# A change to a kernel

A Trainium2 kernel in Tile. Each change is traced through the code before it is run; then its result is given, and at the end why.

## The inputs

From the reference program:

~~~python
D_MODEL = 1024
BATCH = 1
SEQ = 256
DEPTH = 1
GLA_HEADS = 4
GLA_DK = D_MODEL // 2
GLA_DV = D_MODEL
GLA_DKH = GLA_DK // GLA_HEADS
GLA_DVH = GLA_DV // GLA_HEADS
GATE_RANK = 16
GATE_TAU = 16.0
CHUNK = 64
CONV_DIM = D_MODEL
CONV_WIDTH = 3
IN_SIZES = (GLA_DK, GLA_DK, GLA_DV, GATE_RANK, GLA_DV, CONV_DIM, CONV_DIM, CONV_DIM, D_MODEL, D_MODEL)
IN_COLS = sum(IN_SIZES)
IN_SPLITS = tuple(int(s) for s in np.cumsum(IN_SIZES)[:-1])
N_GROUPS = 8
EXPERTS_PER_GROUP = 8
N_EXPERTS = N_GROUPS * EXPERTS_PER_GROUP
TOP_K = 2
D_EXPERT = D_MODEL // 2
MOE_BLOCK = 256
EPS = 1e-6
kernel_name = "hybrid_gla_shortconv_hiermoe_adaln"
_drawn_inputs = setup_inputs
def setup_inputs(seed: int = 0) -> dict:
    key = jax.random.key(seed)
    ks = jax.random.split(key, 24)
    D, L = D_MODEL, DEPTH
    def nrm(k, shape, scale):
        return jax.random.normal(k, shape, jnp.float32) * scale
    return {
        "x": nrm(ks[0], (BATCH, SEQ, D), 1.0),
        "c": nrm(ks[1], (BATCH, D), 1.0),
        "mod_w": nrm(ks[2], (L, D, 6 * D), 0.5 * D ** -0.5),
        "mod_b": nrm(ks[3], (L, 6 * D), 0.02),
        "norm1_g": 1.0 + nrm(ks[4], (L, D), 0.02),
        "w_in": nrm(ks[5], (L, D, IN_COLS), D ** -0.5),
        "gate_w2": nrm(ks[6], (L, GATE_RANK, GLA_DK), GATE_RANK ** -0.5),
        "gate_b": nrm(ks[7], (L, GLA_DK), 0.1),
        "gla_norm_g": 1.0 + nrm(ks[8], (L, GLA_DV), 0.02),
        "conv_w": nrm(ks[9], (L, CONV_WIDTH, CONV_DIM), CONV_WIDTH ** -0.5),
        "w_gla_out": nrm(ks[10], (L, GLA_DV, D), GLA_DV ** -0.5),
        "w_conv_out": nrm(ks[11], (L, CONV_DIM, D), CONV_DIM ** -0.5),
        "w_out": nrm(ks[12], (L, D, D), D ** -0.5),
        "norm2_g": 1.0 + nrm(ks[13], (L, D), 0.02),
        "router_group_w": nrm(ks[14], (L, D, N_GROUPS), D ** -0.5),
        "router_group_b": nrm(ks[15], (L, N_GROUPS), 0.01),
        "router_expert_w": nrm(ks[16], (L, D, N_EXPERTS), D ** -0.5),
        "router_expert_b": nrm(ks[17], (L, N_EXPERTS), 0.01),
        "expert_w1": nrm(ks[18], (L, N_EXPERTS, D, D_EXPERT), D ** -0.5),
        "expert_w3": nrm(ks[19], (L, N_EXPERTS, D, D_EXPERT), D ** -0.5),
        "expert_w2": nrm(ks[20], (L, N_EXPERTS, D_EXPERT, D), D_EXPERT ** -0.5),
        "final_norm_g": 1.0 + nrm(ks[21], (D,), 0.02),
    }
def setup_inputs(seed=0):
    import zlib
    import numpy as np
    out = dict(_drawn_inputs(seed))
    spreads = {}
    factors = {'norm1_g': 5.977,
     'gate_w2': 3.72,
     'gate_b': 8.0,
     'gla_norm_g': 64.0,
     'norm2_g': 24.999,
     'router_group_b': 64.0,
     'router_expert_b': 64.0,
     'final_norm_g': 7.704}
    for name, (base, spread) in spreads.items():
        noise = np.random.default_rng([zlib.crc32(name.encode()), seed]).standard_normal(out[name].shape)
        drawn = base * np.exp(spread * noise) if base else spread * noise
        out[name] = __import__('jax').numpy.asarray(drawn.astype(out[name].dtype))
    for name, factor in factors.items():
        out[name] = (out[name] * factor).astype(out[name].dtype)
    return out
~~~

## The kernel

This version passes the check below. Parts that the changes do not touch are left out, as marked.

~~~python
from contextlib import ExitStack
import concourse.bass as bass
import concourse.tile as tile
from concourse import mybir
from concourse._compat import with_exitstack
F32 = mybir.dt.float32
F32R = mybir.dt.float32r
BF = mybir.dt.bfloat16
I32 = mybir.dt.int32
U32 = mybir.dt.uint32
AF = mybir.ActivationFunctionType
OP = mybir.AluOpType
AX = mybir.AxisListType
D = 1024
KT = 8
TOK = 256
TT = 2
H = 4
NE = 64
CAP = 32
EPG = 4
NGRP = NE // EPG
NU = 12
NOV = 15
EPS = 1e-6
CB, CN1, CN2, CGG, CCW, CGB, NCOL = 0, 48, 56, 64, 72, 96, 100
class Stream:
    def __init__(self, nc, pool, ring, blocks, units):
        self.nc, self.pool, self.ring, self.blocks, self.units = nc, pool, ring, blocks, units
        self.nb, self.at, self.left = 0, {}, [0] * (ring.shape[1] // 4)
        self.tiles, self.tags, self.n = {}, {}, 0
    def bfree(self, i):
        if self.nb < len(self.blocks):
            key, src = self.blocks[self.nb]
            self.nb += 1
            self.at[key] = i
            self.nc.sync.dma_start(self.ring[:, i], src)
            return
        self.left[i // 4] += 1
        if self.left[i // 4] == 4:
            self.free(i // 4)
    def block(self, *key):
        return self.ring[:, self.at[key]]
    def bdone(self, *key):
        self.bfree(self.at.pop(key))
    def slot(self, tag):
        if isinstance(tag, int):
            return self.ring[:, 4 * tag:4 * tag + 4].rearrange("p a b -> p (a b)")
        return self.pool.tile([128, 4096], F32, name="unit", tag=tag)
    def free(self, tag):
        if self.n == len(self.units):
            return
        key, pieces = self.units[self.n]
        self.n += 1
        t = self.slot(tag)
        self.tiles[key], self.tags[key] = t, tag
        for dst, src in pieces:
            self.nc.sync.dma_start(dst(t), src)
    def done(self, key, keep=False):
        tag = self.tags.pop(key)
        del self.tiles[key]
        if not keep:
            self.free(tag)
        return tag
@with_exitstack
def trunk_kernel(ctx: ExitStack, tc: tile.TileContext, xT: bass.AP, c: bass.AP, modw: bass.AP,
# ... lines 67 to 69 left out
    V, S, T, G = nc.vector, nc.scalar, nc.tensor, nc.gpsimd
    sm = ctx.enter_context(tc.tile_pool(name="sm", bufs=1))
    big = ctx.enter_context(tc.tile_pool(name="big", bufs=1))
    pm = ctx.enter_context(tc.tile_pool(name="pm", bufs=1, space=bass.MemoryType.PSUM))
    pz_cm = tc.tile_pool(name="pz", bufs=1, space=bass.MemoryType.PSUM)
    pz = pz_cm.__enter__()
    ctx.enter_context(tc.manual_schedule())
    rot = {"m": 0, "z": 0}
    mring = [0, 1]
    def mt(*shape):
        i = mring[rot["m"] % len(mring)]
        rot["m"] += 1
        return pm.tile([128, *(shape or (512,))], F32, name="m", tag=f"M{i}")
    def zt(*shape):
        i = rot["z"] % 4
        rot["z"] += 1
        return pz.tile([128, *(shape or (2, TOK))], F32, name="z", tag=f"Z{i}")
    def bcast_rows(ap, n):
        return bass.AP(tensor=ap.tensor, offset=ap.offset, ap=[[0, 128], [1, n]])
    def fl(t):
        return t.rearrange("p a b -> p (a b)")
    worder = ["v0", "v1", "q", "k", "r0", "r1", "c0", "c1", "h0", "h1", "b0", "b1",
              "a0", "a1", "g0", "g1", "A0", "A1", "C0", "C1", "O0", "O1"]
    wpos = {n: i for i, n in enumerate(worder)}
    items = [("vA", "v0", i) for i in range(4)] + [("qA", "q", 0), ("qA", "q", 1)]
    items += [("vB", "v1", i) for i in range(4)] + [("qB", "q", 2), ("qB", "q", 3)]
    for n in worder[3:]:
        items += [(n[0], n, i) for i in range(4)]
    mods = [10, 11, 12, 13, 14, *range(21, 33), 40, 42, 43, 45, 46, 47, 48, 49, 50, 51, 53, 54, 55, 56, 58]
    assert len(mods) == 32
    mod_at = {b: (4 + n // 4, n % 4) for n, b in enumerate(mods)}
    blocks = []
    for j in range(len(items) + 3):
        if j < len(items):
            kind, n, i = items[j]
            if kind[0] == "v":
                o = 2 * (kind == "vB")
                blocks += [(("m", o, i), modw[o, :, 1024 * i:1024 * i + 1024]),
                           (("m", o + 1, i), modw[o + 1, :, 1024 * i:1024 * i + 1024])]
            blocks.append((("w", n, i), win[wpos[n], :, 1024 * i:1024 * i + 1024]))
        if j - 3 in mod_at:
            m, i = mod_at[j - 3]
            blocks.append((("m", m, i), modw[m, :, 1024 * i:1024 * i + 1024]))
    units = []
    last = NGRP - 1
    for g in range(NGRP):
        for u in range(NU):
            if g < last or u < KT:
                units.append((("e", g, u), [(lambda t: t, ew[g, u])]))
                continue
            hh, fp = (u - KT) // 2, (u - KT) % 2
            pieces = []
            for i in range(2):
                f = KT + 2 * fp + i
                src = ew[g, f].rearrange("p (j d) -> p j d", j=EPG)[:, :, 512 * hh:512 * hh + 512]
                pieces.append((lambda t, i=i: t[:, 2048 * i:2048 * i + 2048].rearrange("p (j d) -> p j d", j=EPG),
                               src))
            units.append((("e", g, u), pieces))
    ring = big.tile([128, 16, 1024], F32, name="ring", tag="R")
    st = Stream(nc, big, ring, blocks, units)
    def unit(*u):
        return st.tiles[u].rearrange("p (b k) -> p b k", b=4)
    xt = big.tile([128, 4, 1024], F32, name="xt", tag="T5")
    cB, scr = xt[:, 2], xt[:, 3]
    xres = xt[:, 0:2].rearrange("p a (k t) -> p (a k) t", t=TOK)
    for i in range(2):
        nc.sync.dma_start(xres[:, 4 * i:4 * i + 4], xT[:, 4 * i:4 * i + 4])
    nc.sync.dma_start(cB, bcast_rows(c, D))
    colt = sm.tile([128, NCOL], F32, name="colt")
    S.dma_start(colt, cols)
    e11 = big.tile([128, 4096], F32, name="e11", tag="T11")
    smask = e11[:, 0:1024]
# ... lines 142 to 145 left out
    gt2 = sm.tile([128, 1024], F32, name="gt")
    wrt = gt2[:, 0:576].rearrange("p (k e) -> p k e", k=KT)
    rbt = gt2[:, 576:648]
    for i in range(16):
        st.bfree(i)
    G.iota(jp, pattern=[[1, 128]], base=0, channel_multiplier=-1)
    onesf = sm.tile([128, 128], F32, name="onesf")
    V.memset(onesf, 1.0)
    epsc = sm.tile([128, 1], F32, name="epsc")
    V.memset(epsc, EPS)
    onec = onesf[:, 0:1]
    ident = sm.tile([128, 128], F32, name="ident")
    V.tensor_scalar(ident, jp, 0.0, None, op0=OP.is_equal)
    cmask = sm.tile([128, 128], I32, name="cmask")
    V.tensor_scalar(cmask, jp, 0.0, None, op0=OP.is_ge)
    V.memset(cmask[0:64, 64:128], 0)
    tri = sm.tile([128, 128], BF, name="tri")
    V.tensor_scalar(tri, jp, 0.0, None, op0=OP.is_gt)
    onesb = sm.tile([128, 128], BF, name="onesb")
    V.memset(onesb, 1.0)
    io = sm.tile([128, 128], F32, name="io")
    G.iota(io, pattern=[[1, 128]], base=0, channel_multiplier=0, allow_small_or_imprecise_dtypes=True)
    iog = sm.tile([128, NGRP + 4], F32, name="iog")
# ... lines 169 to 172 left out
    P1 = sm.tile([128, 2, TT, 128], F32, name="P1")
# ... lines 174 to 176 left out
    scr2 = sm.tile([128, 256], F32, name="scr2")
    modc = sm.tile([128, 48], F32, name="modc")
    dum = sm.tile([128, 1], F32, name="dum")
    def mod_blk(i, b):
        V.scalar_tensor_tensor(scr, st.block("m", i, b), 1.0, cB, op0=OP.mult, op1=OP.mult,
                               accum_out=modc[:, 4 * i + b:4 * i + b + 1])
        st.bdone("m", i, b)
    def mod_add(i):
        s = slice(4 * i, 4 * i + 4)
        V.tensor_add(modc[:, s], modc[:, s], colt[:, CB + 4 * i:CB + 4 * i + 4])
    tmp = big.tile([128, 2, KT, TOK], F32, name="tmp", tag="T8")
    xnt, hf = tmp[:, 0], tmp[:, 1]
    A1 = sm.tile([128, KT], F32, name="A1")
    hhl = big.tile([128, 2, KT, TOK], F32R, name="hhl", tag="T4")
    hl = (hhl[:, 0], hhl[:, 1])
    b1 = sm.tile([128, KT], F32, name="b1")
    def xnorm(k):
        V.tensor_mul(xnt[:, k], xres[:, k], rstd1)
    def h_mod(k):
        i, b = k // 4, k % 4
        if k > 0:
            mod_blk(2 * i, b)
            mod_blk(2 * i + 1, b)
        S.activation(A1[:, k:k + 1], modc[:, 8 * i + b:8 * i + b + 1], AF.Identity,
                     scale=colt[:, CN1 + k:CN1 + k + 1], bias=b1[:, k:k + 1])
        sh = modc[:, 8 * i + 4 + b:8 * i + 5 + b]
        S.activation(sh, sh, AF.Identity, bias=colt[:, CB + 8 * i + 4 + b:CB + 8 * i + 5 + b])
        S.activation(hf[:, k], xnt[:, k], AF.Identity, scale=A1[:, k:k + 1], bias=sh)
        S.copy(hl[0][:, k], hf[:, k])
    def h_lo(k):
        V.tensor_sub(hl[1][:, k], hf[:, k], hl[0][:, k].bitcast(F32))
    V.tensor_mul(xnt[:, 0:4], xres[:, 0:4], xres[:, 0:4])
    S.activation(xnt[:, 4:8], xres[:, 4:8], AF.Square)
    S.activation(cB, cB, AF.Silu)
    S.activation(dum, epsc, AF.Sqrt)
    for n in (4, 2, 1):
        V.tensor_add(xnt[:, 0:n], xnt[:, 0:n], xnt[:, n:2 * n])
    ps = mt(2, 256)
    for tt in range(TT):
        T.matmul(ps[:, tt, 0:1], xnt[:, 0, 128 * tt:128 * tt + 128], onec, start=True, stop=True)
    rc = sm.tile([128, TT], F32, name="rc")
    S.activation(rc, ps[:, :, 0], AF.Sqrt, bias=epsc, scale=1.0 / D)
    for i in range(2):
        V.tensor_scalar(b1[:, 4 * i:4 * i + 4], colt[:, CB + 8 * i:CB + 8 * i + 4], 1.0, None, op0=OP.add)
    V.tensor_mul(b1, b1, colt[:, CN1:CN1 + 8])
    mod_blk(0, 0)
    V.reciprocal(rc, rc)
    pr1 = mt()
    for tt in range(TT):
        T.transpose(pr1[:, 128 * tt:128 * tt + 128], rc[:, tt:tt + 1].to_broadcast([128, 128]), ident)
    rstd1 = pr1[:, :TOK]
    mod_blk(1, 0)
    xnorm(0)
    P = {}
    for b, (kind, n, i) in enumerate(items):
        P.setdefault(n if kind[0] not in "vq" else kind, b)
    sp = {}
    def split_h(b):
        if b >= len(items):
            return
        kind, n, i = items[b]
        if b % 2 == 0:
            sp[b // 2] = big.tile([128, 2, 2, 1024], F32R, name="sp", tag=f"T{6 + b // 2 % 2}")
        S.copy(sp[b // 2][:, b % 2, 0], st.block("w", n, i))
    def split_l(b):
        if b >= len(items):
            return
        kind, n, i = items[b]
        t = sp[b // 2][:, b % 2]
        V.tensor_sub(t[:, 1], st.block("w", n, i), t[:, 0].bitcast(F32))
        st.bdone("w", n, i)
    PASSES = ((0, 0), (0, 1), (1, 0))
    def mm_blk(b, ps, rhs, k0=0, k1=KT, clear=True):
        t = sp[b // 2][:, b % 2].rearrange("p s (k m) -> p s k m", k=KT)
        for k in range(k0, k1):
            for n, (ws, rs) in enumerate(PASSES):
                T.matmul(ps, t[:, ws, k], rhs[rs][:, k], start=(clear and k == 0 and n == 0),
                         stop=(k == KT - 1 and n == 2), skip_group_check=True)
    def mm_q(b, kind, i, pq):
        t = sp[b // 2][:, b % 2].rearrange("p s (j k m) -> p s j k m", j=2, k=4)
        for j in range(2):
            for k in range(4):
                for n, (ws, rs) in enumerate(PASSES):
                    T.matmul(pq[i % 2][:, j], t[:, ws, j, k], hl[rs][:, k + 4 * (i // 2)],
                             start=(kind == "qA" and j == 0 and k == 0 and n == 0),
                             stop=(kind == "qB" and j == 1 and k == 3 and n == 2), skip_group_check=True)
    def mm_v(b, kk, pv):
        t = sp[b // 2][:, b % 2]
        for tt in range(TT):
            for n, (ws, rs) in enumerate(PASSES):
                for hh in range(2):
                    T.matmul(pv[tt][hh], hl[rs][:, kk, 128 * tt:128 * tt + 128],
                             t[:, ws, 512 * hh:512 * hh + 512],
                             start=(kk == 0 and n == 0), stop=(kk == 7 and n == 2))
    def prep(b):
        kind, n, i = items[b]
        k = 4 * (kind == "vB") + i
        if kind[0] == "v":
            h_mod(k)
        if b > 0:
            split_l(b - 1)
        split_h(b)
        if kind[0] == "v":
            if k < KT - 1:
                xnorm(k + 1)
            h_lo(k)
    def small_loads():
        S.dma_start(wgt, wgd)
        S.dma_start(gw2t, gw2)
    def late_loads():
        S.dma_start(wrt, wr)
        S.dma_start(rbt, bcast_rows(rb, 72))
    L = {}
    ga = big.tile([128, 4, H, TOK], F32, name="ga", tag="T9")
    gb = big.tile([128, 4, H, TOK], F32, name="gb", tag="T10")
    la, bb, eb, enb = (ga[:, i] for i in range(4))
    ekb, qt, kt_, ks = (gb[:, i] for i in range(4))
    decay = sm.tile([128, H, 4], F32, name="decay")
    b4 = bb.rearrange("p h (c t) -> p (h c) t", t=64)
    def gate0():
        ps = mt()
        for k in range(KT):
            j = k % 4
            T.matmul(ps[32 * j:32 * j + 32, :TOK], wgt[:, k], hf[:, k], start=(k < 4), stop=(k >= 4))
        L["pg"] = ps
    def gate0b():
        S.copy(gdt, L["pg"][:, :TOK])
    def gate1(i):
        ps = mt(2, TOK)
        for j in range(2):
            h = 2 * i + j
            T.matmul(ps[:, j], gw2t[:, 128 * h:128 * h + 128], gdt, start=True, stop=True)
        L["pg", i] = ps
    def gate1b():
        for h in range(H):
            S.activation(la[:, h], L["pg", h // 2][:, h % 2], AF.Identity, bias=colt[:, CGB + h:CGB + h + 1])
    def gate2():
        S.activation(bb, la, AF.Abs)
        S.activation(bb, bb, AF.Exp, scale=-1.0)
    def gate3():
        S.activation(bb, bb, AF.Ln, bias=onec)
    def gate4():
        V.scalar_tensor_tensor(la, la, 0.0, bb, op0=OP.min, op1=OP.subtract)
        V.tensor_tensor_scan(fl(bb), smask, fl(la), 0.0, op0=OP.mult, op1=OP.add)
    def gate5():
        S.activation(eb, bb, AF.Exp, scale=1.0 / 16)
    def gate6():
        V.tensor_sub(ekb.rearrange("p h (c t) -> p (h c) t", t=64),
                     b4[:, :, 63:64].to_broadcast([128, 16, 64]), b4)
        S.activation(enb, bb, AF.Exp, scale=-1.0 / 16)
    def gate7():
        V.tensor_copy(decay, eb.rearrange("p h (c t) -> p h c t", t=64)[:, :, :, 63])
        S.activation(ekb, ekb, AF.Exp, scale=1.0 / 16)
    def gla_setup():
        g2 = big.tile([128, 4, 1024], F32, name="gc", tag="T11")
        L["kst"] = g2[:, 0].rearrange("p (t d) -> p t d", t=2)
        L["at"] = g2[:, 1].rearrange("p (t h i) -> p t h i", t=2, h=H)
        for ch, i in ((1, 2), (2, 3), (3, 0)):
            L["S", ch] = g2[:, i].rearrange("p (h d) -> p h d", h=H)
        G.memset(g2[:, 1], 0.0)
    def gla_kst():
        L["pk"] = []
        for tt in range(TT):
            ps = mt(H, 128)
            for h in range(H):
                T.transpose(ps[:, h], ks[:, h, 128 * tt:128 * tt + 128], ident)
            L["pk"].append(ps)
    def gla_kst2():
        for tt in range(TT):
            S.copy(L["kst"][:, tt], fl(L["pk"][tt]))
    def gla_attn():
        L["pa"] = []
        for tt in range(TT):
            s = slice(128 * tt, 128 * tt + 128)
            ps = mt(H, 128)
            for h in range(H):
                T.matmul(ps[:, h], kt_[:, h, s], qt[:, h, s], start=True, stop=True)
            L["pa"].append(ps)
    def gla_attn2(tt):
        V.copy_predicated(L["at"][:, tt], cmask[:, None, :].to_broadcast([128, H, 128]), L["pa"][tt])
    def gla_state(ch):
        tt, r = ch // 2, slice(64 * (ch % 2), 64 * (ch % 2) + 64)
        L["ps"] = []
        for hp in range(2):
            ps = mt(2, 256)
            for j in range(2):
                h = 2 * hp + j
                T.matmul(ps[:, j], L["kst"][r, tt, 128 * h:128 * h + 128],
                         L["v"][r, tt, 256 * h:256 * h + 256], start=True, stop=True)
            L["ps"].append(ps)
    def gla_state2(ch):
        new = L["S", ch + 1]
        for h in range(H):
            if ch == 0:
                S.copy(new[:, h], L["ps"][h // 2][:, h % 2])
            else:
                V.scalar_tensor_tensor(new[:, h], L["S", ch][:, h], decay[:, h, ch:ch + 1],
                                       L["ps"][h // 2][:, h % 2], op0=OP.mult, op1=OP.add)
    def gla_o(h):
        ps = mt(2, TOK)
        vt = L["v"]
        for a in range(2):
            f = 256 * h + 128 * a
            for tt in range(TT):
                s = slice(128 * tt, 128 * tt + 128)
                T.matmul(ps[:, a, s], vt[:, tt, f:f + 128], L["at"][:, tt, h],
                         start=(a == 0 and tt == 0), stop=False, skip_group_check=True)
            for ch in range(1, 4):
                s = slice(64 * ch, 64 * ch + 64)
                T.matmul(ps[:, a, s], L["S", ch][:, h, 128 * a:128 * a + 128], qt[:, h, s],
                         start=False, stop=(a == 1 and ch == 3), skip_group_check=True)
        L["po", h] = ps
    def gla_o2(h):
        S.copy(L["o"][:, 2 * h:2 * h + 2], L["po", h])
        S.activation(L["osq"][:, 2 * h:2 * h + 2], L["po", h], AF.Square)
    def gla_ss():
        ps = mt()
        for a in range(2):
            for h in range(H):
                T.matmul(ps[32 * h:32 * h + 32, :TOK], onesf[:, :32], L["osq"][:, 2 * h + a],
                         start=(a == 0), stop=(a == 1))
        L["pr"] = ps
    def gla_ss2():
        S.activation(scr2, L["pr"][:, :TOK], AF.Sqrt, bias=epsc, scale=1.0 / 256)
    def gla_ss3():
        V.reciprocal(scr2, scr2)
    def gla_ss4():
        L["rso"] = []
        for h in range(H):
            if h % 2 == 0:
                L["rso"].append(mt(2, TOK))
            T.matmul(L["rso"][h // 2][:, h % 2], P1[:, h // 2, h % 2], scr2, start=True, stop=True)
    def o_norm(h):
        oT = L["o"]
        o = oT[:, 2 * h:2 * h + 2]
        V.tensor_mul(o, o, L["rso"][h // 2][:, h % 2:h % 2 + 1].to_broadcast([128, 2, TOK]))
        for k in (2 * h, 2 * h + 1):
            V.scalar_tensor_tensor(oT[:, k], oT[:, k], colt[:, CGG + k:CGG + k + 1], L["sr"][:, k],
                                   op0=OP.mult, op1=OP.mult)
    def put_h(dst, x, s):
        S.copy(dst[:, 0, s], x)
    def put_l(dst, x, s):
        V.tensor_sub(dst[:, 1, s], x, dst[:, 0, s].bitcast(F32))
    def o_split(h, f):
        if f is put_h and h == 0:
            L["ohl"] = big.tile([128, 2, KT, TOK], F32R, name="ohl", tag="T10")
        f(L["ohl"], L["o"][:, 2 * h:2 * h + 2], slice(2 * h, 2 * h + 2))
    def conv_tap0(s):
        for k in range(s.start, s.stop):
            S.activation(L["cu"][:, 1, k], L["cu"][:, 0, k], AF.Identity, scale=colt[:, CCW + 16 + k:CCW + 17 + k])
    def conv_taps(s):
        for k in range(s.start, s.stop):
            u, t = L["cu"][:, 0, k], L["cu"][:, 1, k]
            for j in (1, 0):
                d = 2 - j
                V.scalar_tensor_tensor(t[:, d:], u[:, :TOK - d], colt[:, CCW + 8 * j + k:CCW + 8 * j + k + 1],
                                       t[:, d:], op0=OP.mult, op1=OP.add)
    todo = {}
    def at(i, f, *a):
        todo.setdefault(i, []).append((f, a))
    def pre(i, f, *a):
        todo.setdefault((i, "pre"), []).append((f, a))
    at(1, small_loads)
    at(10, late_loads)
    at(10, gate0)
    pre(11, gate0b)
    at(12, gate1, 0)
    at(12, gate1, 1)
    pre(13, gate1b)
    pre(13, gate2)
    pre(14, gate3)
    pre(15, gate4)
    at(15, gate5)
    pre(16, gate6)
    pre(16, gate7)
    r = P["r0"] + 2
    pre(r, gla_setup)
    pre(r + 1, gla_kst)
    pre(r + 1, gla_attn)
    pre(r + 2, gla_kst2)
    pre(r + 2, gla_attn2, 0)
    pre(r + 3, gla_attn2, 1)
    pre(r + 4, gla_state, 0)
    pre(r + 5, gla_state2, 0)
    pre(r + 5, gla_state, 1)
    pre(r + 6, gla_state2, 1)
    pre(r + 6, gla_state, 2)
    pre(r + 7, gla_state2, 2)
    pre(r + 8, gla_o, 0)
    pre(r + 8, gla_o, 1)
    pre(r + 9, gla_o2, 0)
    pre(r + 9, gla_o2, 1)
    pre(r + 9, gla_o, 2)
    pre(r + 9, gla_o, 3)
    pre(r + 10, gla_o2, 2)
    at(r + 10, gla_o2, 3)
    pre(r + 12, gla_ss)
    pre(r + 13, gla_ss2)
    pre(r + 14, gla_ss3)
    pre(r + 15, gla_ss4)
    for h in range(H):
        at(r + 15 + 2 * h, o_norm, h)
        at(r + 21 + 2 * h, o_split, h, put_h)
        at(r + 22 + 2 * h, o_split, h, put_l)
    for b, (m, i) in mod_at.items():
        at(b, mod_blk, m, i)
        if i == 3:
            at(b, mod_add, m)
    A2 = sm.tile([128, KT], F32, name="A2")
    B2 = modc[:, 24:32]
    rconst = sm.tile([128, 72], F32, name="rconst")
    ssq = sm.tile([128, TT, 4], F32, name="ssq")
    r8 = xt[:, 2:4].rearrange("p a b -> p (a b)")
    def pre_router():
        V.scalar_tensor_tensor(A2, modc[:, 32:40], 1.0, colt[:, CN2:CN2 + 8], op0=OP.add, op1=OP.mult)
        ps = mt()
        for k in range(KT):
            T.matmul(ps[:, :72], B2[:, k:k + 1].to_broadcast([128, 128]), wrt[:, k],
                     start=(k == 0), stop=(k == KT - 1))
        V.tensor_add(rconst, ps[:, :72], rbt)
        V.tensor_mul(wrt, wrt, A2[:, :, None].to_broadcast([128, KT, 72]))
        S.activation(dum, epsc, AF.Sqrt)
    at(74, pre_router)
    def x1_stats(q):
        pt = mt(TT, 2, 128)
        for j in range(2):
            for tt in range(TT):
                s = slice(128 * tt, 128 * tt + 128)
                k = 2 * q + j
                T.matmul(L["pl"][:, tt, :72], xres[:, k, s], wrt[:, k], start=(k == 0 and tt == 0),
                         stop=(k == 7), skip_group_check=True)
                T.transpose(pt[:, tt, j], xres[:, k, s], ident)
        for tt in range(TT):
            S.activation(scr2, fl(pt[:, tt]), AF.Square, accum_out=ssq[:, tt, q:q + 1])
        acc4 = L["acc"].rearrange("p t (q d) -> p t q d", q=4)
        S.copy(acc4[:, :, q], pt.rearrange("p t j d -> p t (j d)"))
    pv = [[zt(512) for _ in range(2)] for _ in range(TT)]
    pq = [pm.tile([128, 2, TOK], F32, name="m", tag=f"M{2 + i}") for i in range(2)]
    ps = None
    def conv_setup():
        L["cu"] = big.tile([128, 2, KT, TOK], F32, name="cu", tag="T11")
    def c_evac(s, ps):
        S.copy(L["cu"][:, 0, s], ps)
    def q_evac():
        for j in range(2):
            V.scalar_tensor_tensor(qt[:, 2 * j:2 * j + 2], pq[j], 128.0 ** -0.5, eb[:, 2 * j:2 * j + 2],
                                   op0=OP.mult, op1=OP.mult)
        mring[:] = [0, 1, 2, 3]
        rot["m"] = 0
    def k_evac(s, ps):
        V.tensor_mul(ks[:, s], ps, ekb[:, s])
        V.tensor_mul(kt_[:, s], ps, enb[:, s])
    def evac(b, kind, n, i, ps):
        half = int(n[1:] or 0)
        q = 2 * half + i // 2
        s = slice(2 * q, 2 * q + 2)
        if kind == "vB" and i == 3:
            t = big.tile([128, 2, 2048], F32, name="vo", tag="T8")
            L["v"] = t[:, 0].rearrange("p (t d) -> p t d", t=2)
            L["o"] = t[:, 1].rearrange("p (k t) -> p k t", k=KT)
            for tt in range(TT):
                for hh in range(2):
                    S.copy(L["v"][:, tt, 512 * hh:512 * hh + 512], pv[tt][hh])
        elif kind == "qB" and i == 3:
            at(b + 4, q_evac)
        if i % 2 == 0:
            return
        if kind == "k":
            pre(17, k_evac, s, ps)
        elif kind == "r":
            if q == 0:
                t = big.tile([128, 2, KT, TOK], F32, name="so", tag="T9")
                L["sr"], L["osq"] = t[:, 0], t[:, 1]
            S.activation(L["sr"][:, s], ps, AF.Silu)
        elif kind == "c":
            if q == 0:
                pre(b + 5, conv_setup)
            pre(b + 5, c_evac, s, ps)
        elif kind == "h":
            V.tensor_mul(L["cu"][:, 0, s], L["cu"][:, 0, s], ps)
            at(b + 1, conv_tap0, s)
            at(b + 2, conv_taps, s)
        elif kind == "b":
            if q == 0:
                L["chl"] = big.tile([128, 2, KT, TOK], F32R, name="chl", tag="T9")
            x = L["cu"][:, 1, s]
            V.tensor_mul(x, x, ps)
            at(b + 1, put_h, L["chl"], x, s)
            at(b + 2, put_l, L["chl"], x, s)
            if q == 3:
                at(b + 2, st.free, "T11")
        elif kind in "ag":
            if kind == "a" and q == 0:
                L["sg"] = big.tile([128, 2, KT, TOK], F32, name="sg", tag="T8")
            S.activation(L["sg"][:, 0 if kind == "a" else 1, s], ps, AF.Sigmoid)
        elif kind == "A":
            V.tensor_mul(L["sg"][:, 0, s], L["sg"][:, 0, s], ps)
            if q == 3:
                st.free("T10")
        elif kind == "C":
            if q == 0:
                L["yhl"] = big.tile([128, 2, KT, TOK], F32R, name="yhl", tag="T4")
            y, t = L["sg"][:, 0, s], L["sg"][:, 1, s]
            V.tensor_mul(t, t, ps)
            V.tensor_add(y, y, t)
            put_h(L["yhl"], y, s)
            if q < 3:
                at(b + 1, put_l, L["yhl"], y, s)
            else:
                put_l(L["yhl"], y, s)
                at(b + 2, o_setup)
        elif kind == "O":
            for k in range(2 * q, 2 * q + 2):
                V.scalar_tensor_tensor(xres[:, k], ps[:, k % 2], modc[:, 16 + k:17 + k], xres[:, k],
                                       op0=OP.mult, op1=OP.add)
            at(b + 1, x1_stats, q)
    def o_setup():
        st.free("T9")
        wk = big.tile([128, 2, TT, D], F32, name="wk", tag="T8")
        L["acc"], L["h2"] = wk[:, 0], wk[:, 1]
        L["pl"] = mt(2, 128)
        mring.remove((rot["m"] - 1) % 4)
        rot["m"] = 0
    def run(b):
        for f, a in todo.pop(b, []):
            f(*a)
# ... lines 603 to 606 left out
    for b, (kind, n, i) in enumerate(items):
        if i % 2 == 0 and kind[0] not in "vq":
            ps = zt()
        early = items[min(b + 3, nb - 1)][0][0] in "vq"
        if b + 2 < nb and items[b + 2][1] == "q" and not early:
            split_l(b + 2)
        if early:
            prep(b + 3)
        else:
            split_h(b + 3)
        if pend:
# ... lines 618 to 622 left out
        if kind[0] == "v":
            mm_v(b, 4 * (kind == "vB") + i, pv)
        elif kind[0] == "q":
            mm_q(b, kind, i, pq)
        else:
            rhs = {"A": "ohl", "C": "chl", "O": "yhl"}.get(kind)
            rhs = hl if rhs is None else (L[rhs][:, 0], L[rhs][:, 1])
            if n == "O0" and i == 0:
                mm_blk(b, ps[:, 0], rhs, 0, 6)
                mm_blk(b + 1, ps[:, 1], rhs, 0, 6, clear=False)
                mm_blk(b, ps[:, 0], rhs, 6, 8)
            elif n == "O0" and i == 1:
                mm_blk(b, ps[:, 1], rhs, 6, 8)
            else:
                mm_blk(b, ps[:, i % 2], rhs)
        pend = (kind, n, i, ps)
    for t in ("T6", "T7", "T4"):
        st.free(t)
    run(nb)
    evac(nb, *pend)
# ... lines 643 to 645 left out
    rs = sm.tile([128, 4], F32, name="rs")
    pl = L["pl"]
    V.tensor_reduce(rs[:, 2:4], ssq, axis=AX.X, op=OP.add)
    S.activation(rs[:, 0:2], rs[:, 2:4], AF.Sqrt, bias=epsc, scale=1.0 / D)
    V.reciprocal(rs[:, 0:2], rs[:, 0:2])
    o = [0]
    def scratch(*shape):
        n = 1
        for d in shape:
            n *= d
        t = r8[:, o[0]:o[0] + n]
        o[0] += n
        assert o[0] <= 2048
        if len(shape) == 2:
            t = t.rearrange("p (a b) -> p a b", a=shape[0])
        return t
# ... lines 662 to 666 left out
    OO = scratch(4, 64).rearrange("p (t k) e -> p t k e", t=2)
# ... lines 668 to 675 left out
    osum = sm.tile([128, 2, 64], BF, name="osum")
    rank = sm.tile([128, 2, 2], F32, name="rank")
    dst = sm.tile([128, 2, 2], F32, name="dst")
    dov = sm.tile([128, 2, 2], F32, name="dov")
    wt = sm.tile([128, 2, 2], F32, name="wt")
    dg = sm.tile([128, 4, NGRP], F32, name="dg")
    dgo = sm.tile([128, 4, 4], F32, name="dgo")
    ebi = sm.tile([128, 3, 16], I32, name="ebi")
    for tt in range(TT):
        V.scalar_tensor_tensor(lg[:, tt], pl[:, tt, :72], rs[:, tt:tt + 1], rconst, op0=OP.mult, op1=OP.add)
    for tt in range(TT):
        V.max(gm[:, tt], lg[:, tt, :8])
        V.max_index(gi[:, tt], gm[:, tt], lg[:, tt, :8])
    V.tensor_copy(gif, gi[:, :, 0])
    for tt in range(TT):
        S.activation(h2[:, tt], acc[:, tt], AF.Copy, scale=rs[:, tt:tt + 1])
    V.tensor_tensor(oh8, io[:, None, :8].to_broadcast([128, 2, 8]), gif[:, :, None].to_broadcast([128, 2, 8]),
                    op=OP.is_equal)
    V.tensor_mul(pr.rearrange("p t (g e) -> p t g e", g=8), lg[:, :, 8:72].rearrange("p t (g e) -> p t g e", g=8),
                 oh8[:, :, :, None].to_broadcast([128, 2, 8, 8]))
    V.tensor_reduce(el, pr.rearrange("p t (g e) -> p t e g", g=8), axis=AX.X, op=OP.add)
    for tt in range(TT):
        V.max(em[:, tt], el[:, tt])
        V.max_index(ei[:, tt], em[:, tt], el[:, tt])
    V.tensor_copy(eid, ei[:, :, 0:2])
    V.scalar_tensor_tensor(eid, gif[:, :, None].to_broadcast([128, 2, 2]), 8.0, eid, op0=OP.mult, op1=OP.add)
    V.tensor_tensor(OO, io[:, None, None, :64].to_broadcast([128, 2, 2, 64]),
                    eid[:, :, :, None].to_broadcast([128, 2, 2, 64]), op=OP.is_equal)
    V.tensor_add(osum, O1, O2)
    V.tensor_scalar(dst, eid, float(CAP), None, op0=OP.mult)
# ... lines 706 to 710 left out
    T.matmul(pc[:, 2], onesb, osum[:, 1], start=False, stop=True)
    S.copy(cnt, pc[:, 2])
    V.tensor_mul(prr, pc[:, 0:2, None, :].to_broadcast([128, 2, 2, 64]), OO)
    V.tensor_reduce(rank, prr, axis=AX.X, op=OP.add)
    V.tensor_scalar(big8, rank, float(CAP), 8192.0, op0=OP.is_ge, op1=OP.mult)
    V.tensor_add(dst, dst, rank)
# ... lines 717 to 720 left out
    pa = ctx.enter_context(tc.tile_pool(name="pa", bufs=2, space=bass.MemoryType.PSUM))
    mring[:] = [(mring[0] + i) % 4 for i in range(4)]
    rot["m"] = 0
    def weights():
        V.tensor_scalar(nm[:, :, 0], gm[:, :, 0], -1.0, None, op0=OP.mult)
        V.tensor_scalar(nm[:, :, 1], em[:, :, 0], -1.0, None, op0=OP.mult)
        for tt in range(TT):
            S.activation(ex[:, tt], lg[:, tt, :8], AF.Exp, bias=nm[:, tt, 0:1], accum_out=zz[:, tt, 0:1])
            S.activation(ex[:, tt], el[:, tt], AF.Exp, bias=nm[:, tt, 1:2], accum_out=zz[:, tt, 1:2])
            S.activation(pw[:, tt], em[:, tt, 0:2], AF.Exp, bias=nm[:, tt, 1:2])
        V.reciprocal(zz, zz)
        for tt in range(TT):
# ... lines 733 to 735 left out
        for tt in range(TT):
            V.tensor_scalar(wt[:, tt], pw[:, tt], rs[:, 2 + tt:3 + tt], zz[:, tt, 0:1], op0=OP.mult, op1=OP.mult)
    def overflow_tables():
        V.tensor_scalar(xb, cnt, float(CAP), None, op0=OP.is_gt)
        for m in range(2, 8):
            V.scalar_tensor_tensor(xb, cnt, float(CAP * m), xb, op0=OP.is_gt, op1=OP.add)
        V.tensor_tensor_scan(incl, onesf[:, :64], xb, 0.0, op0=OP.mult, op1=OP.add)
        V.tensor_sub(excl, incl, xb)
        for k, ot in enumerate((O1, O2)):
            for tt in range(TT):
                V.scalar_tensor_tensor(pr[:, tt], excl, 1.0, ot[:, tt], op0=OP.mult, op1=OP.mult,
                                       accum_out=ovs[:, tt, k:k + 1])
        V.scalar_tensor_tensor(dov, ovs, float(CAP), rank, op0=OP.mult, op1=OP.add)
        V.tensor_scalar(big8, rank, float(CAP), 8192.0, op0=OP.is_lt, op1=OP.mult)
        V.scalar_tensor_tensor(dov, dov, -float(CAP), big8, op0=OP.add, op1=OP.add)
        V.tensor_sub(dgo, dov.rearrange("p t k -> p (t k)")[:, :, None].to_broadcast([128, 4, 4]),
                     iog[:, None, 0:4].to_broadcast([128, 4, 4]))
# ... lines 753 to 756 left out
        ef = fl(pr)[:, 0:NOV]
        V.tensor_reduce(ef, cmp, axis=AX.X, op=OP.add)
        V.tensor_scalar(ebi[:, 0, :NOV], ef, float(NE - 1), None, op0=OP.min)
        V.tensor_scalar(ebi[:, 1, :NOV], ebi[:, 0, :NOV], 2, None, op0=OP.arith_shift_right)
        V.tensor_scalar(ebi[:, 2, :NOV], ebi[:, 0, :NOV], 3, None, op0=OP.bitwise_and)
        V.tensor_copy(ebi[:, 0, 15:16], incl[:, 63:64])
    Pm = sm.tile([128, TT, 128], F32, name="Pm")
    gt, gT = gt2[:, 0:512], gt2[:, 512:1024].rearrange("p (f s) -> p f s", f=4)
    X = {}
    def slots(key, d, i):
        for k in range(2):
            for tt in range(TT):
                V.tensor_scalar(P1[:, k, tt], io, d[:, 2 * tt + k, i:i + 1], None, op0=OP.is_equal)
        V.tensor_add(Pm, P1[:, 0], P1[:, 1])
    def gather(key, i):
        xg = X["xg"][i % 2]
        for hh in range(2):
            ps = mt(4, 128)
            for k in range(4):
                for tt in range(TT):
                    f = 512 * hh + 128 * k
                    T.matmul(ps[:, k], h2[:, tt, f:f + 128], Pm[:, tt], start=(tt == 0), stop=(tt == 1))
            for k in range(4):
                kk = 4 * hh + k
                if k % 2 == 0:
                    S.activation(xg[:, kk], ps[:, k], AF.Identity, bias=B2[:, kk:kk + 1], scale=A2[:, kk:kk + 1])
                else:
                    V.tensor_scalar(xg[:, kk], ps[:, k], A2[:, kk:kk + 1], B2[:, kk:kk + 1],
                                    op0=OP.mult, op1=OP.add)
        X[key] = xg
    def slot_weights(key):
        for tt in range(TT):
            V.tensor_scalar(P1[:, 1, tt], P1[:, 1, tt], wt[:, tt, 1:2], None, op0=OP.mult)
            V.scalar_tensor_tensor(P1[:, 0, tt], P1[:, 0, tt], wt[:, tt, 0:1], P1[:, 1, tt],
                                   op0=OP.mult, op1=OP.add)
        ps = mt(TT, 128)
        for tt in range(TT):
            T.transpose(ps[:, tt], P1[:, 0, tt], ident)
        pwt = sm.tile([128, TT, 128], F32, name="pwt", bufs=2)
        S.copy(pwt, ps)
        X["w", key] = pwt
    def tile_mm(ps, lhsT, w, first, last):
        for hh in range(2):
            for j in range(EPG):
                T.matmul(ps[32 * j:32 * j + 32, 512 * hh:512 * hh + 512], lhsT[:, 32 * j:32 * j + 32],
                         w[:, j, 512 * hh:512 * hh + 512], start=first, stop=last)
    def l1_unit(ps, key, u, w):
        tile_mm(ps, X[key][:, u], w, u == 0, u == KT - 1)
    def act(ps):
        S.activation(gt, ps[:, 0:512], AF.Silu)
        V.tensor_mul(gt, gt, ps[:, 512:1024])
        p = mt(4, 128)
        for f in range(4):
            T.transpose(p[:, f], gt[:, 128 * f:128 * f + 128], ident)
        S.copy(gT, p)
    def l2_unit(ps, f, w):
        tile_mm(ps, gT[:, f], w, f == 0, f == 3)
    def evac_y(ps, hs=(0, 1)):
        s = slice(512 * hs[0], 512 * hs[-1] + 512)
        V.tensor_mul(X["y"][:, s], ps[:, s], X["g2r"][:, s])
    def combine(key, hs=(0, 1)):
        pwt = X["w", key]
        for hh in hs:
            for tt in range(TT):
                s = slice(512 * hh, 512 * hh + 512)
                ps = mt()
                T.matmul(ps, pwt[:, tt], X["y"][:, s], start=True, stop=True)
                V.tensor_add(acc[:, tt, s], acc[:, tt, s], ps)
# ... lines 825 to 828 left out
    def after_start():
        weights()
        overflow_tables()
        S.activation(dum, epsc, AF.Silu)
    def after_start2():
        slot_weights(0)
        for hh in range(2):
            p = mt(4, 128)
            for k in range(4):
                cc = 40 + 4 * hh + k
                T.transpose(p[:, k], modc[:, cc:cc + 1].to_broadcast([128, 128]), ident)
            S.copy(X["g2r"][:, 512 * hh:512 * hh + 512], fl(p))
    def overflow(tag):
        n = nc.values_load(ebi[0:1, 0, 15:16], min_val=0, max_val=NOV)
        rows = ew.rearrange("g u p (j d) -> (g u p) j d", j=EPG)
        with tc.If(n > 0):
            for og in range(4):
                with tc.If(n > 4 * og):
# ... lines 847 to 852 left out
                    def load(u):
                        t = st.slot(tag).rearrange("p (j d) -> p j d", j=EPG)
                        for j in range(EPG):
                            hi, lo = regs[min(j, nb - 1)]
                            nc.sync.dma_start(t[:, j:j + 1], rows[bass.ds(hi * (NU * 128) + u * 128, 128),
                                                                 bass.ds(lo, 1)])
                        return t
# ... lines 860 to 862 left out
                    ps = pa.tile([128, D], F32, name="a")
# ... lines 864 to 866 left out
                    ps = pa.tile([128, D], F32, name="a")
# ... lines 868 to 871 left out
    OVG = NGRP - 3
    fgr = h2[:, 0]
    sq = h2[:, 1]
    for g in range(NGRP):
# ... lines 876 to 883 left out
        ps = pa.tile([128, D], F32, name="a")
# ... lines 885 to 900 left out
        ps = pa.tile([128, D], F32, name="a")
# ... lines 902 to 908 left out
    for hh in range(2):
# ... lines 910 to 922 left out
    for tt in range(TT):
# ... lines 924 to 929 left out
_INS = ["xT", "c", "modw", "cols", "win", "wgd", "gw2", "wr", "rb", "fg", "ew"]
def layouts(inp):
    import numpy as np
    a = {k: np.asarray(v) for k, v in inp.items()}
    def col(v):
        return v.reshape(-1, 128).T
    def fm(w):
        return w.reshape(KT, 128, 4, 128).transpose(1, 2, 0, 3).reshape(128, 4096)
    units = [(1, 0), (0, 0), (1, 1), (0, 1)] + [(ch, i) for ch in (2, 3, 4, 5) for i in range(2)]
    mw = a["mod_w"][0].reshape(D, 6, 2, 4, 128).transpose(1, 2, 4, 3, 0)
    mods = [mw[u].reshape(128, 4096) for u in units]
# ... lines 941 to 958 left out
    return {
# ... lines 960 to 963 left out
        "gw2": np.tile(np.pad(a["gate_w2"][0], ((0, 16), (0, 0))), (4, 1)),
# ... lines 965 to 968 left out
def kernel(**inputs):
# ... lines 970 to 974 left out
    for name, a in layouts(inputs).items():
        a = np.ascontiguousarray(a)
        arrays[f"in_{name}_dram"] = a
        args[name] = nc.dram_tensor(f"in_{name}_dram", a.shape, mybir.dt.from_np(a.dtype), kind="ExternalInput").ap()
    res = nc.dram_tensor("out_0_dram", (TOK, D), F32, kind="ExternalOutput").ap()
# ... lines 980 to 984 left out
~~~

## The check

Each version is built for the chip and then run in the instruction-level simulator with its race detector on. The run must end, and the outputs must be finite and agree with the reference within bounds. A version can fail by a data race, a semaphore race, a deadlock, NaN or inf, wrong values, a read of memory that it has not written, or a refusal by the build. The simulator fills memory that was never written with NaN and refuses most reads of bytes that still belong to an earlier tile. Tile gives a tile its slot at its first write; tiles of one tag take their slots in the order in which the code first writes them, while other ready work may be reordered; a deadlock over slots is found when the kernel is built.

## Change 1, to the kernel above

~~~diff
--- before.py
+++ after.py
@@ -95,7 +95,7 @@
     items += [("vB", "v1", i) for i in range(4)] + [("qB", "q", 2), ("qB", "q", 3)]
     for n in worder[3:]:
         items += [(n[0], n, i) for i in range(4)]
-    mods = [10, 11, 12, 13, 14, *range(21, 33), 40, 42, 43, 45, 46, 47, 48, 49, 50, 51, 53, 54, 55, 56, 58]
+    mods = [*range(21, 23), *range(27, 34), *range(46, 64), 64, 65, 66, 67, 68]
     assert len(mods) == 32
     mod_at = {b: (4 + n // 4, n % 4) for n, b in enumerate(mods)}
     blocks = []
@@ -307,25 +307,29 @@
             h = 2 * i + j
             T.matmul(ps[:, j], gw2t[:, 128 * h:128 * h + 128], gdt, start=True, stop=True)
         L["pg", i] = ps
-    def gate1b():
+    def gate_abs():
         for h in range(H):
-            S.activation(la[:, h], L["pg", h // 2][:, h % 2], AF.Identity, bias=colt[:, CGB + h:CGB + h + 1])
+            S.activation(bb[:, h], L["pg", h // 2][:, h % 2], AF.Abs, bias=colt[:, CGB + h:CGB + h + 1])
+    def gate_min():
+        for h in (2, 3, 0, 1):
+            V.tensor_scalar(la[:, h], L["pg", h // 2][:, h % 2], colt[:, CGB + h:CGB + h + 1], 0.0,
+                            op0=OP.add, op1=OP.min)
     def gate2():
-        S.activation(bb, la, AF.Abs)
         S.activation(bb, bb, AF.Exp, scale=-1.0)
     def gate3():
         S.activation(bb, bb, AF.Ln, bias=onec)
     def gate4():
-        V.scalar_tensor_tensor(la, la, 0.0, bb, op0=OP.min, op1=OP.subtract)
+        V.tensor_sub(la, la, bb)
         V.tensor_tensor_scan(fl(bb), smask, fl(la), 0.0, op0=OP.mult, op1=OP.add)
     def gate5():
         S.activation(eb, bb, AF.Exp, scale=1.0 / 16)
     def gate6():
         V.tensor_sub(ekb.rearrange("p h (c t) -> p (h c) t", t=64),
                      b4[:, :, 63:64].to_broadcast([128, 16, 64]), b4)
-        S.activation(enb, bb, AF.Exp, scale=-1.0 / 16)
     def gate7():
         V.tensor_copy(decay, eb.rearrange("p h (c t) -> p h c t", t=64)[:, :, :, 63])
+    def gate8():
+        S.activation(enb, bb, AF.Exp, scale=-1.0 / 16)
         S.activation(ekb, ekb, AF.Exp, scale=1.0 / 16)
     def gla_setup():
         g2 = big.tile([128, 4, 1024], F32, name="gc", tag="T11")
@@ -442,42 +446,46 @@
     pre(11, gate0b)
     at(12, gate1, 0)
     at(12, gate1, 1)
-    pre(13, gate1b)
-    pre(13, gate2)
-    pre(14, gate3)
-    pre(15, gate4)
-    at(15, gate5)
-    pre(16, gate6)
-    pre(16, gate7)
-    r = P["r0"] + 2
-    pre(r, gla_setup)
-    pre(r + 1, gla_kst)
-    pre(r + 1, gla_attn)
-    pre(r + 2, gla_kst2)
-    pre(r + 2, gla_attn2, 0)
-    pre(r + 3, gla_attn2, 1)
-    pre(r + 4, gla_state, 0)
-    pre(r + 5, gla_state2, 0)
-    pre(r + 5, gla_state, 1)
-    pre(r + 6, gla_state2, 1)
-    pre(r + 6, gla_state, 2)
-    pre(r + 7, gla_state2, 2)
-    pre(r + 8, gla_o, 0)
-    pre(r + 8, gla_o, 1)
-    pre(r + 9, gla_o2, 0)
-    pre(r + 9, gla_o2, 1)
-    pre(r + 9, gla_o, 2)
-    pre(r + 9, gla_o, 3)
-    pre(r + 10, gla_o2, 2)
-    at(r + 10, gla_o2, 3)
-    pre(r + 12, gla_ss)
-    pre(r + 13, gla_ss2)
-    pre(r + 14, gla_ss3)
-    pre(r + 15, gla_ss4)
+    pre(13, gate_abs)
+    pre(14, gate2)
+    at(13, gate_min)
+    pre(15, gate3)
+    at(16, gate4)
+    at(17, gate5)
+    at(17, gate6)
+    pre(18, gate7)
+    pre(18, gate8)
+    at(19, lambda: k_evac(0))
+    at(20, lambda: q_evac())
+    at(20, lambda: k_evac(1))
+    at(20, gla_setup)
+    at(21, gla_kst)
+    pre(22, gla_kst2)
+    at(22, gla_attn)
+    pre(23, gla_attn2, 0)
+    pre(24, gla_attn2, 1)
+    at(24, gla_state, 0)
+    pre(25, gla_state2, 0)
+    at(25, gla_state, 1)
+    pre(26, gla_state2, 1)
+    at(26, gla_state, 2)
+    pre(27, gla_state2, 2)
+    at(29, gla_o, 0)
+    at(29, gla_o, 1)
+    pre(30, gla_o2, 0)
+    pre(30, gla_o2, 1)
+    at(30, gla_o, 2)
+    at(30, gla_o, 3)
+    pre(31, gla_o2, 2)
+    pre(31, gla_o2, 3)
+    at(33, gla_ss)
+    pre(34, gla_ss2)
+    at(35, gla_ss3)
+    at(37, gla_ss4)
     for h in range(H):
-        at(r + 15 + 2 * h, o_norm, h)
-        at(r + 21 + 2 * h, o_split, h, put_h)
-        at(r + 22 + 2 * h, o_split, h, put_l)
+        at(39 + 2 * h, o_norm, h)
+        at(42 + 2 * h, o_split, h, put_h)
+        at(43 + 2 * h, o_split, h, put_l)
     for b, (m, i) in mod_at.items():
         at(b, mod_blk, m, i)
         if i == 3:
@@ -523,9 +531,28 @@
                                    op0=OP.mult, op1=OP.mult)
         mring[:] = [0, 1, 2, 3]
         rot["m"] = 0
-    def k_evac(s, ps):
-        V.tensor_mul(ks[:, s], ps, ekb[:, s])
-        V.tensor_mul(kt_[:, s], ps, enb[:, s])
+    def k_evac(j):
+        s = slice(2 * j, 2 * j + 2)
+        V.tensor_mul(ks[:, s], L["pk", j], ekb[:, s])
+        V.tensor_mul(kt_[:, s], L["pk", j], enb[:, s])
+    def b_evac(q, ps):
+        if q == 0:
+            L["chl"] = big.tile([128, 2, KT, TOK], F32R, name="chl", tag="T9")
+        x = L["cu"][:, 1, 2 * q:2 * q + 2]
+        V.tensor_mul(x, x, ps)
+    def b_high(q):
+        s = slice(2 * q, 2 * q + 2)
+        put_h(L["chl"], L["cu"][:, 1, s], s)
+    def b_low(q):
+        s = slice(2 * q, 2 * q + 2)
+        put_l(L["chl"], L["cu"][:, 1, s], s)
+        if q == 3:
+            st.free("T11")
+    def r_evac(q, ps):
+        if q == 0:
+            t = big.tile([128, 2, KT, TOK], F32, name="so", tag="T9")
+            L["sr"], L["osq"] = t[:, 0], t[:, 1]
+        S.activation(L["sr"][:, 2 * q:2 * q + 2], ps, AF.Silu)
     def evac(b, kind, n, i, ps):
         half = int(n[1:] or 0)
         q = 2 * half + i // 2
@@ -536,35 +563,25 @@
             L["o"] = t[:, 1].rearrange("p (k t) -> p k t", k=KT)
             for tt in range(TT):
                 for hh in range(2):
-                    S.copy(L["v"][:, tt, 512 * hh:512 * hh + 512], pv[tt][hh])
-        elif kind == "qB" and i == 3:
-            at(b + 4, q_evac)
+                    (V.tensor_copy if tt else S.copy)(L["v"][:, tt, 512 * hh:512 * hh + 512], pv[tt][hh])
         if i % 2 == 0:
             return
         if kind == "k":
-            pre(17, k_evac, s, ps)
+            L["pk", q] = ps
         elif kind == "r":
-            if q == 0:
-                t = big.tile([128, 2, KT, TOK], F32, name="so", tag="T9")
-                L["sr"], L["osq"] = t[:, 0], t[:, 1]
-            S.activation(L["sr"][:, s], ps, AF.Silu)
+            pre(b + 5, r_evac, q, ps)
         elif kind == "c":
             if q == 0:
-                pre(b + 5, conv_setup)
-            pre(b + 5, c_evac, s, ps)
+                pre(b + 4, conv_setup)
+            pre(b + 4, c_evac, s, ps)
         elif kind == "h":
             V.tensor_mul(L["cu"][:, 0, s], L["cu"][:, 0, s], ps)
             at(b + 1, conv_tap0, s)
             at(b + 2, conv_taps, s)
         elif kind == "b":
-            if q == 0:
-                L["chl"] = big.tile([128, 2, KT, TOK], F32R, name="chl", tag="T9")
-            x = L["cu"][:, 1, s]
-            V.tensor_mul(x, x, ps)
-            at(b + 1, put_h, L["chl"], x, s)
-            at(b + 2, put_l, L["chl"], x, s)
-            if q == 3:
-                at(b + 2, st.free, "T11")
+            pre(b + 4, b_evac, q, ps)
+            at(b + 5, b_high, q)
+            at(b + 6, b_low, q)
         elif kind in "ag":
             if kind == "a" and q == 0:
                 L["sg"] = big.tile([128, 2, KT, TOK], F32, name="sg", tag="T8")
~~~

### Trace

1. Hunks.
- `mods`: 32 new trip numbers for blocks of `modc` 16 to 47; ring order changes.
- Gate: `gate1b` becomes `gate_abs` (ACT) and `gate_min` (DVE), both reading the `pg` banks; `enb` moves to `gate8`.
- Schedule: absolute trip numbers; touches M0 to M3, T8 to T11.
- `k_evac(j)`, `b_evac`, `b_high`, `b_low`, `r_evac`: later reads of Z tiles; T9 and T11 used later.
- `evac`: DVE copies half of `v`; `q_evac` moves from trip 16 to 20; `conv_setup` from `pre(b + 5)` to `pre(b + 4)`.

2. Item numbers: vA 0-3, qA 4-5, vB 6-9, qB 10-11, k 12-15, r 16-23, c 24-31, h 32-39, b 40-47, a 48-55, g 56-63, A 64-71, C 72-79, O 80-87. Item b-1 is evacuated at trip b, as the tail `evac(nb, *pend)` agrees. The lines holding the loop's calls are left out. The passing code has `pre(15, gate4)` and `at(15, gate5)`, and gate5 must read the scanned `bb`, so `pre` of a trip comes before `at`.

3. Are there 32 mods, and is each block loaded in time? 2+7+18+5 = 32. A mod for trip b is listed at j=b+3, beside the weight split at trip b. The last is 68, at j=71. The ring holds 16 ahead, and the last 16 blocks are items 72 to 87 as before. Each reload is issued after its consuming instruction in the code, so it waits only on earlier work. The last `mod_add` is at 68; `pre_router` at 74 and the O evacuation from 82 read later.

4. Is the gate arithmetic the same? Before: min(z,0) - ln(1+exp(-|z|)) with z = pg + bias. Now `AF.Abs` with the bias gives |z|, and `op0=OP.add, op1=OP.min` gives min(z,0). `V.tensor_sub(la, la, bb)` joins them at 16 after Ln at 15. All of `bb` and `la` is written by name first. One PSUM tensor input and a [128,1] SBUF scalar on DVE are legal.

ACT and DVE now read the same two banks. The Trainium skill's PSUM page says even two reads collide there. The accesses are within one tile's tensor, and Tile serialises any two engines on a bank in a tensor, so an order exists.

5. Order of the rest: eb and the ekb difference at 17, decay, enb and Exp of ekb at `pre(18)`, `k_evac(0)` at 19, `q_evac` and `k_evac(1)` at 20. `L["pk", 0]` is set at 14 and `L["pk", 1]` at 16. `L["pk"]` in `gla_kst` is another key. The lambdas look the functions up at trip time, after their definitions.

6. Z banks, taken round four:
- k uses Z0 (12) and Z1 (14); Z0 is rewritten at 20 after the read at 19, Z1 at 22 after 20.
- r: Z2, Z3, Z0, Z1 are read at `pre` 23, 25, 27, 29; reused at 24, 26, 28, 30.
- c: read at 30, 32, 34, 36; reused at 32, 34, 36, 38.
- b: read at 46, 48, 50, 52; reused at 48, 50, 52, 54.
All reads come first.

7. M banks. Until 20 the ring is M0, M1 and no `mt` is called between 13 and 20, so holding `pq` in M2, M3 is safe. After `rot["m"] = 0`: kst M0, M1 at 21; attn M2, M3 at 22; state 0 M0, M1 at 24; state 1 M2, M3 at 25; state 2 M0, M1 at 26; `gla_o` 0 and 1 M2, M3 at 29; 2 and 3 M0, M1 at 30; `gla_ss` M2 at 33; `gla_ss4` M3, M0 at 37, held to 45. The next call is at 74. Each earlier tile is read out first: kst at 22, attn at 23 and 24, states at 25, 26, 27, outputs at 30 and 31.

8. T8, T9, T10. `so` (T9) is first written at 23, after the last reads of `ga` at 20. `sr` is last read by `o_norm(3)` at 45; `chl` takes T9, first written at 47. `ohl` (T10) starts at 42, after `gla_o` last reads `qt` at 30. `L["o"]` is last read at 43+6 = 49; `sg` takes T8 at the evacuation of trip 50. The C products read `chl` from 72, after `b_low(3)` at 54.

9. T11. `e11`'s mask is last read at 16; `gla_setup` writes at 20. Item 25 is evacuated at 26, so `conv_setup` and `c_evac` run at `pre(30)`: ACT writes `cu`. But `at(30, gla_o, 2)` and `at(30, gla_o, 3)` read `L["S", ch]` and `L["at"]`, in the old T11 tile, later in the code. Is this a cycle?

The `cu` copy needs the old tile's release, hence the PE matmuls of `gla_o(3)`. Those need M0 and M1 (released by DVE's `gla_state2(2)` at 27), `qt`, `v`, `at` and `S`, all written by 27. PE's queue ahead of them holds item 29 and earlier: its `sp` halves were split at earlier trips, and its Z0 bank was released by `r_evac` at `pre(27)`, ahead of the copy on ACT. So nothing PE needs stands behind the blocked copy, and the wait graph has no cycle. ACT merely stalls until PE passes `gla_o(3)`.

The hazard that remains is a builder that under `manual_schedule` takes all instructions in one global order; then the copy could find no slot and the build would report a deadlock. The stated slot rule keeps only first writes of a tag in order and lets other ready work go ahead, so the matmuls may go first. `cu` gets its slot only after release, so no stale read follows either.

10. Correction to step 9's scope: c's second write at 32 and the h products from 34 come after the stall; c for q=3 is at 36 against h at 40. Taps end at 42, before `b_evac(0)` at 46. `st.free("T11")` at 54 comes after `b_low(3)` and waits only on earlier work; later ring loads on the sync queue sit behind it without feeding it.

11. `V.tensor_copy` from `pv[1]` to SBUF is legal, and each bank has one reader. No new pool tile is added, so space is unchanged.

12. Weighing: values, keys, banks and most tag turns close. The riskiest place is T11 at trip 30, where a new tile's first write stands before the old tile's last reads. It is closed by `at(30, gla_o, 3)` depending on nothing behind the blocked ACT copy. If it fails, it will be a slot deadlock at the build. The forecast is a pass, with that doubt kept.

Verdict before the run: it passes the check (chance of passing: 57 in 100).

### Result

The version passed the check.

## Why change 1 passed

A near version deadlocked:

~~~text
DeadlockException: Deadlock detected!
Tile chl_1558 (needed by I-1600, InstTensorCopy from kernel.py::422) is waiting for a slot of tag 'T9' of pool 'big' (bufs=1); all of that tag's slots are held by so_870.
If the tiles on a line above must be live at the same time, raise bufs= for their tag or give some of them another tag.
  line 990, in kernel: with tile.TileContext(nc) as tc:
~~~

From that version to this one:

~~~diff
--- before.py
+++ after.py
@@ -310,8 +310,7 @@
     def gate_abs():
         for h in range(H):
-            V.tensor_scalar(bb[:, h], L["pg", h // 2][:, h % 2], colt[:, CGB + h:CGB + h + 1], 0.0,
-                            op0=OP.add, op1=OP.abs_max)
+            S.activation(bb[:, h], L["pg", h // 2][:, h % 2], AF.Abs, bias=colt[:, CGB + h:CGB + h + 1])
     def gate_min():
-        for h in range(H):
+        for h in (2, 3, 0, 1):
             V.tensor_scalar(la[:, h], L["pg", h // 2][:, h % 2], colt[:, CGB + h:CGB + h + 1], 0.0,
                             op0=OP.add, op1=OP.min)
@@ -450,5 +449,5 @@
     pre(13, gate_abs)
     pre(14, gate2)
-    pre(14, gate_min)
+    at(13, gate_min)
     pre(15, gate3)
     at(16, gate4)
@@ -537,4 +536,17 @@
         V.tensor_mul(ks[:, s], L["pk", j], ekb[:, s])
         V.tensor_mul(kt_[:, s], L["pk", j], enb[:, s])
+    def b_evac(q, ps):
+        if q == 0:
+            L["chl"] = big.tile([128, 2, KT, TOK], F32R, name="chl", tag="T9")
+        x = L["cu"][:, 1, 2 * q:2 * q + 2]
+        V.tensor_mul(x, x, ps)
+    def b_high(q):
+        s = slice(2 * q, 2 * q + 2)
+        put_h(L["chl"], L["cu"][:, 1, s], s)
+    def b_low(q):
+        s = slice(2 * q, 2 * q + 2)
+        put_l(L["chl"], L["cu"][:, 1, s], s)
+        if q == 3:
+            st.free("T11")
     def r_evac(q, ps):
         if q == 0:
@@ -568,12 +580,7 @@
             at(b + 2, conv_taps, s)
         elif kind == "b":
-            if q == 0:
-                L["chl"] = big.tile([128, 2, KT, TOK], F32R, name="chl", tag="T9")
-            x = L["cu"][:, 1, s]
-            V.tensor_mul(x, x, ps)
-            at(b + 1, put_h, L["chl"], x, s)
-            at(b + 2, put_l, L["chl"], x, s)
-            if q == 3:
-                at(b + 2, st.free, "T11")
+            pre(b + 4, b_evac, q, ps)
+            at(b + 5, b_high, q)
+            at(b + 6, b_low, q)
         elif kind in "ag":
             if kind == "a" and q == 0:
~~~

The place that could most easily break is tag T9. `so` holds `L["sr"]`, last read by `o_norm(3)` at trip 45 (39 + 2·3). `chl` needs the same single slot.

Item 41 is evacuated at trip 42. Now `pre(b + 4, b_evac, q, ps)` only multiplies into `cu` at 46, and `at(b + 5, b_high, q)` makes the first write of `chl` at 47, two trips after the last read.

The near version wrote it by `at(b + 1, put_h, L["chl"], x, s)`, at 43. The message has `chl_1558` waiting for T9 held by `so_870`; the waiting copy is likely this `put_h`. The likely cycle: that ACT copy waits for `o_norm(3)` on DVE. Ahead of `o_norm(3)` at 45, registered earlier, stands `put_l` for h = 1, which needs its `put_h` at 44 on ACT, behind the blocked copy. The Trainium skill gives ScalarE and VectorE strict FIFO queues; the slot rule is the check's.

The starting kernel also wrote `chl` at 43, but its `o_norm(3)` was at r + 15 + 6 = 39, with r = 18.

T11 at trip 30 also builds: nothing `gla_o(3)` needs stands behind the blocked `c_evac`.

On a chip. No chip run of this version is shown, and a pass in the simulator leaves that open.

The trace in hindsight. Step 8 decides it: `sr` last read at 45, `chl` "first written at 47"; both recount. Step 12 ranks T11 riskiest, but the near version, with the same `conv_setup` lines, was stopped on T9.

One loose phrase, step 1: "32 new trip numbers". Each of the 32 blocks does move to a different trip, but as numbers 19 stood in the old `mods` (21, 22, 27 to 32, 46 to 51, 53 to 56, 58) and 13 are new.

Step 2's placing of `pre` before `at` is inferred, since the calls are left out; step 9's PE order at trip 30 rests on the same lines. The pass settles step 9's doubt about a T11 deadlock for this build.

To carry over. When a schedule change delays a tile's last reads, compare that trip with the first write of the next tile of the same single-slot tag. Under `manual_schedule`, if the write comes first in the code, follow the engines' in-order queues to see whether the remaining reads need anything behind the blocked write.
